# A change to a kernel

A Trainium2 kernel in Tile for eight cores. Each change is traced through the code before it is run; then its result is given, and at the end why.

## The inputs

From the reference program:

~~~python
D_MODEL = 2048
BATCH = 1
SEQ = 256
DEPTH = 1
GLA_HEADS = 4
GLA_DK = D_MODEL // 2 // GLA_HEADS
GLA_DV = D_MODEL // GLA_HEADS
GLA_QK_W = GLA_HEADS * GLA_DK
GLA_V_W = GLA_HEADS * GLA_DV
GLA_LOWRANK = 16
GLA_GATE_NORM = 16.0
GLA_CHUNK = 64
DIL_PATTERNS = ((128, 1), (512, 4), (2048, 16))
DIL_SLOTS = 8
DIL_HEAD_DIM = 128
DIL_W = DIL_SLOTS * DIL_HEAD_DIM
DIL_STEPS = 128
DIL_BLOCK = 128
N_DIL_HEADS = len(DIL_PATTERNS) * DIL_SLOTS
REL_BUCKETS = 32
REL_MAX_DIST = 2048
D_FF = -(-8 * D_MODEL // (3 * 256)) * 256
RMS_EPS = 1e-6
NEG_INF = -1e30
D_IN = 2 * GLA_QK_W + 2 * GLA_V_W + GLA_LOWRANK + 3 * len(DIL_PATTERNS) * DIL_W + 2 * D_MODEL
kernel_name = "hybrid_gla_dilated_gated_merge"
_first_inputs = setup_float32
_narrow_inputs = setup_float32
~~~

The reference program's inputs, by name, type and shape, before any split over the cores:

~~~text
x: bfloat16 [1, 256, 2048]
attn_norm: bfloat16 [1, 2048]
w_in: bfloat16 [1, 2048, 19472]
w_gk_up: bfloat16 [1, 16, 1024]
b_gk: bfloat16 [1, 1024]
gla_norm: bfloat16 [1, 512]
b_gate: bfloat16 [1, 4096]
w_branch_gla: bfloat16 [1, 2048, 2048]
w_branch_dil: bfloat16 [1, 1024, 2048]
w_out: bfloat16 [1, 2048, 2048]
ffn_norm: bfloat16 [1, 2048]
w_ffn_in: bfloat16 [1, 2048, 11264]
w_ffn_out: bfloat16 [1, 5632, 2048]
rel_bias: bfloat16 [32, 24]
final_norm: bfloat16 [2048]
~~~

## The kernel

This version passes the check below.

~~~python
import math
import ml_dtypes
import numpy as np
import concourse.bass as bass
from concourse import mybir
from concourse.replica_groups import get_cc_xor_peer_info
BF = mybir.dt.bfloat16
F32 = mybir.dt.float32
U8 = mybir.dt.uint8
ACTF = mybir.ActivationFunctionType
ALU = mybir.AluOpType
AX = mybir.AxisListType
PE = mybir.EngineType.PE
ENG = {PE, mybir.EngineType.DVE, mybir.EngineType.Activation, mybir.EngineType.Pool}
ALL = ("core_a", "core_b", "hbm")
HEAD = ("core_a", "core_b")
D = 2048
NK = D // 128
FF = 5632
FC = FF // 8
EPS = 1e-6
NEG = -1e30
OFF_K, OFF_V, OFF_G, OFF_LR, OFF_DIL = 1024, 2048, 4096, 6144, 6160
OFF_GA = OFF_DIL + 9 * 1024
OFF_GB = OFF_GA + 2048
DILS = (1, 4, 16)
def input_shard_spec():
    return {
        "w_gk_up": (None, None, HEAD),
        "b_gk": (None, HEAD),
        "gla_norm": (None, "hbm"),
        "w_branch_gla": (None, None, ALL),
        "w_branch_dil": (None, None, ALL),
        "w_out": (None, None, ALL),
        "ffn_norm": (None, ALL),
        "w_ffn_out": (None, None, ALL),
        "final_norm": (ALL,),
    }
def _bucket(dist):
    max_exact = 16
    d = np.maximum(dist, 1).astype(np.float64)
    large = max_exact + (np.log(d / max_exact) / math.log(2048 / max_exact) * 16).astype(np.int64)
    large = np.minimum(large, 31)
    return np.where(dist < max_exact, dist, large).astype(np.int32)
NB = [min(128 * d, 256) // d + 1 for d in DILS]
NB0 = [sum(NB[:g]) for g in range(4)]
def _onehot():
    t = np.zeros((32, NB0[3]), np.float32)
    for g, dil in enumerate(DILS):
        dist = np.arange(NB[g]) * dil
        t[_bucket(dist), NB0[g] + np.arange(NB[g])] = 1.0
    return t.astype(ml_dtypes.bfloat16)
def kernel(tc, ins, outs):
    nc = tc.nc
    out = outs[0]
    V, S, G, T, SY = nc.vector, nc.scalar, nc.gpsimd, nc.tensor, nc.sync
    pid = nc.partition_id()
    hd = pid // 2
    w_in = ins["w_in"][0].rearrange("(k p) c -> p k c", p=128)
    w_fi = ins["w_ffn_in"][0].rearrange("(k p) (t c) -> p k t c", p=128, t=2)
    x_in = ins["x"][0].rearrange("(t p) c -> p t c", p=128)
    c_onehot = nc.inline_tensor(_onehot(), name="c_onehot")
    jj, ii = np.meshgrid(np.arange(128), np.arange(128), indexing="ij")
    am = ((jj <= ii) & (jj // 64 == ii // 64)).astype(np.uint8)
    c_am = nc.inline_tensor(np.concatenate([am, am], 1), name="c_am")
    qsc = np.ones((8, 128), np.float32)
    qsc[[0, 3, 6]] = 128.0**-0.5
    c_qs = nc.inline_tensor(qsc, name="c_qs")
    bt_dram = nc.dram_tensor("bt_dram", [1, 1536], BF)
    from contextlib import ExitStack
    sync_dep = mybir.DependencyInfo(mybir.DependencyClass.Sync, mybir.DependencyReason.SCHED_ONLY)
    wq = []
    def wload(out_ap, in_ap, depth=3):
        ins_ = SY.dma_start(out=out_ap, in_=in_ap)
        wq.append(ins_.ins)
        while hold:
            tc.add_manual_dep(ins_.ins, hold.pop().name, sync_dep, reason="held until the exchange is out")
        if depth and len(wq) > depth:
            tc.add_manual_dep(ins_.ins, wq[-1 - depth].name, sync_dep, reason="bounded prefetch")
    hold = []
    def gate_after(i):
        hold.append(i.ins)
    def split(pool, col, name):
        n = col.shape[-1]
        hl = pool.tile([128, 2, n], BF, name=name)
        G.tensor_copy(hl[:, 0, :], col[:])
        G.tensor_tensor(hl[:, 1, :], col[:], hl[:, 0, :], ALU.subtract)
        return hl
    def spread(ps_ap, hl, t):
        n = hl.shape[1]
        for v in range(n):
            T.matmul(ps_ap, lhsT=hl[:, v, t : t + 1].to_broadcast([128, 128]), rhs=idb[:], start=v == 0, stop=v == n - 1)
    fl = lambda ap: ap.rearrange("p a b -> p (a b)")
    GRP = [list(range(8))]
    HS = [slice(0, 128), slice(128, 256)]
    es = ExitStack()
    with es:
        P = es.enter_context(tc.sbuf_pool(name="persist", bufs=1))
        WR = es.enter_context(tc.sbuf_pool(name="wreg", bufs=1))
        PS = es.enter_context(tc.psum_pool(name="ps", bufs=1))
        def psum(shape, dt=F32, tag="mm", name=None):
            return PS.tile(shape, dt, name=name or tag, tag=tag, bufs={"mm": 3, "att": 3, "sc": 1}[tag])
        wQ = WR.tile([128, NK, 256], BF, name="wQ", offset=0)
        wD = WR.tile([128, NK, 1152], BF, name="wD", offset=8192)
        xr = WR.tile([128, 2, D], BF, name="xr", offset=47104)
        wV = WR.tile([128, NK, 256], BF, name="wV", offset=55296)
        wGo = WR.tile([128, NK, 256], BF, name="wGo", offset=63488)
        wF = WR.tile([128, NK, 2 * FC + 64], BF, name="wF", offset=0)
        wX = WR.tile([128, 8, 6, 256], BF, name="wX", offset=47104)
        wG = P.tile([128, NK, 512], BF, name="wG")
        wBd = P.tile([128, 8, 256], BF, name="wBd")
        wBg = P.tile([128, NK, 256], BF, name="wBg")
        wO = P.tile([128, NK, 256], BF, name="wO")
        idb = P.tile([128, 128], BF, name="idb")
        vecT = P.tile([128, 32], F32, name="vecT")
        halfb = P.tile([128, 4], F32, name="halfb")
        hgla = P.tile([128, 2], F32, name="hgla")
        hffn = P.tile([128, 2], F32, name="hffn")
        mhalf = P.tile([128, 2], F32, name="mhalf")
        ones_bf = P.tile([128, 1], BF, name="ones_bf")
        gfin = P.tile([128, 256], BF, name="gfin")
        xT = P.tile([128, 2, 256], F32, name="xT")
        xTg = P.tile([128, 2, 256], F32, name="xTg")
        tgate = P.tile([128, 4, 256], BF, name="tgate")
        t1 = P.tile([128, 2, 256], F32, name="t1")
        x1b = P.tile([128, 2, 256], BF, name="x1b")
        stats_all = P.tile([128, 8, 2], F32, name="stats_all")
        lr_all = P.tile([128, 256], BF, name="lr_all")
        qk2 = P.tile([128, 2, 2, 256], BF, name="qk2")
        m_buf = [P.tile([128, 8, 2, 128], BF, name=f"m_buf{h}") for h in range(2)]
        rx = P.tile([128, 8, 256], BF, name="rx")
        od_all = P.tile([128, 8, 256], BF, name="od_all")
        og_all = [P.tile([128, 8, 2, 128], BF, name=f"og_all{h}") for h in range(2)]
        sq_all = [P.tile([128, 9], F32, name=f"sq_all{h}") for h in range(2)]
        m_all = [t[:] for t in m_buf]
        x1_all = og_all
        cc1 = tc.collective(
            replica_groups=GRP,
            sems=17,
            shared_outs=[stats_all[:], lr_all[:], qk2[:], rx[:], od_all[:]] + m_all + [t[:] for t in og_all] + [t[:, 0:8] for t in sq_all],
        )
        def sender(cc):
            sems = list(cc.sems)
            def send(dst, src, pat, how="repeat"):
                sm = sems.pop(0)
                cc.remote_dma_broadcast_einops(dst, src, remote_sem=sm, **{how: pat})
                cc.wait_inc(sm, 16, acquire=[dst])
            def part(dst, src, pat, sm):
                sm = sm or sems.pop(0)
                cc.remote_dma_broadcast_einops(dst, src, remote_sem=sm, repeat=pat)
                return sm
            send.part = part
            send.take = lambda: sems.pop(0)
            return send
        with tc.sbuf_pool(name="temps", bufs=1) as A, cc1 as cc, tc.manual_schedule(engines=ENG):
            send = sender(cc)
            hT = A.tile([128, NK, 256], BF, name="hT")
            f2k = lambda name, shape: A.tile(shape, F32, name=name, tag="f2k", bufs=5)
            warm = A.tile([128, 128], BF, name="warm")
            V.memset(warm[:], 0.5)
            pw = psum([128, 128], tag="sc")
            def keep_warm(n):
                for _ in range(n):
                    T.matmul(pw[:], lhsT=warm[:], rhs=warm[:], start=True, stop=True)
            def x_load(q, ts=slice(0, 2), eng=SY):
                eng.dma_start(out=xr[:, ts, q * 512 : q * 512 + 512], in_=x_in[:, ts, q * 512 : q * 512 + 512])
            def col_load(dst, base, n, step, depth=3):
                for k0 in range(0, NK, step):
                    ks = slice(k0, k0 + step)
                    wload(dst[:, ks, :], w_in[:, ks, bass.ds(base, n)], depth)
            G.memset(idb[:], 0.0)
            G.affine_select(out=idb[:], in_=idb[:], compare_op=ALU.not_equal, fill=1.0, base=0, pattern=[[-1, 128]], channel_multiplier=1)
            def q_load(k0, n):
                ks = slice(k0, k0 + n)
                wload(wQ[:, ks, :], w_in[:, ks, bass.ds((pid % 2) * 1024 + hd * 256, 256)], 0)
            x_load(0, slice(0, 1))
            x_load(0, slice(1, 2), S)
            x_load(1)
            vecA = A.tile([16, 128], BF, name="vecA")
            S.dma_start(out=vecA[:], in_=ins["attn_norm"][0].rearrange("(r c) -> r c", c=128))
            x_load(2, eng=S)
            wact = A.tile([128, 1], BF, name="wact")
            S.copy(wact[:], warm[:, 0:1])
            q_load(0, 2)
            q_load(2, 2)
            q_load(4, 4)
            x_load(3, slice(0, 1))
            x_load(3, slice(1, 2))
            for k0 in range(8, 16, 2):
                q_load(k0, 2)
            wlr = A.tile([128, 2, 16], BF, name="wlr")
            SY.dma_start(out=wlr[:], in_=w_in[:, bass.ds(pid * 2, 2), OFF_LR : OFF_LR + 16])
            wgk = A.tile([128, 256], BF, name="wgk")
            for c0 in range(0, 1024, 256):
                col_load(wD[:, :, c0 : c0 + 256], pid * 1024 + OFF_DIL + c0, 256, 8 if c0 else 4, 3 if c0 else 5)
                if c0 == 0:
                    SY.dma_start(out=wgk[:], in_=ins["w_gk_up"][0].unsqueeze(0).to_broadcast([8, 16, 256]))
            col_load(wD[:, :, 1024:1152], pid * 128 + OFF_DIL + 8 * 1024, 128, 8)
            col_load(wV, pid * 256 + OFF_V, 256, 16)
            col_load(wGo, pid * 256 + OFF_G, 256, 16)
            G.memset(mhalf[:], -0.5)
            G.memset(ones_bf[:], 1.0)
            for t_ in sq_all:
                G.memset(t_[:, 8:9], EPS)
            scm = f2k("scm", [128, 8, 64])
            G.memset(scm[:], 1.0)
            G.memset(scm[:, :, 0:1], 0.0)
            keep_warm(18)
            def norm_cols():
                pv = psum([128, 16], BF, tag="sc")
                T.transpose(pv[:], vecA[:], idb[0:16, 0:16])
                V.tensor_copy(vecT[:, 0:16], pv[:])
            def x_transpose(q4, mid=None):
                kts = (q4 * 4, q4 * 4 + 2)
                pts = [psum([128, 2, 256], BF, tag={6: "att", 8: "sc"}.get(kt, "mm")) for kt in kts]
                def pair(kt, pt, t):
                    for j in range(2):
                        T.transpose(pt[:, j, t * 128 : t * 128 + 128], xr[:, t, (kt + j) * 128 : (kt + j) * 128 + 128], idb[:])
                if q4 in (0, 3):
                    for t in range(2):
                        for kt, pt in zip(kts, pts):
                            pair(kt, pt, t)
                        if q4 == 0 and t == 0:
                            keep_warm(2)
                    if q4 == 0:
                        keep_warm(2)
                        norm_cols()
                for kt, pt in zip(kts, pts):
                    if q4 in (1, 2):
                        for t in range(2):
                            pair(kt, pt, t)
                    if mid and kt % 4 == 0:
                        mid()
                    if kt % 4 == 0:
                        evac = V.tensor_tensor(hT[:, kt : kt + 2, :], pt[:], vecT[:, kt : kt + 2].unsqueeze(2).to_broadcast([128, 2, 256]), ALU.mult)
                    else:
                        for j in range(2):
                            S.activation(hT[:, kt + j, :], pt[:, j, :], ACTF.Copy, scale=vecT[:, kt + j : kt + j + 1])
                return evac
            def proj(ps_ap, wt, ks=range(NK)):
                first = None
                for kt in ks:
                    mi = T.matmul(ps_ap, lhsT=wt(kt), rhs=hT[:, kt, :], start=kt == 0, stop=kt == NK - 1)
                    first = first or mi
                return first
            def proj_tok(ps_ap, t, wt):
                for kt in range(NK):
                    T.matmul(ps_ap, lhsT=hT[:, kt, t * 128 : t * 128 + 128], rhs=wt(kt), start=kt == 0, stop=kt == NK - 1)
            pq = [psum([128, 256], tag="att") for _ in range(2)]
            def qk(ks):
                for d in range(2):
                    proj(pq[d][:], lambda kt: wQ[:, kt, d * 128 : d * 128 + 128], ks)
            x_transpose(0)
            xi = x_transpose(1)
            qs = A.tile([128, 1], F32, name="qs")
            qi = G.dma_start(out=qs[:], in_=c_qs[bass.ds(pid, 1), :].rearrange("a p -> p a"))
            rbt = A.tile([32, 3], BF, name="rbt")
            rbv = ins["rel_bias"].rearrange("b (g s) -> b g s", s=8)
            G.dma_start(out=rbt[:].unsqueeze(2), in_=rbv[:, :, bass.ds(pid, 1)])
            onehot = A.tile([32, NB0[3]], BF, name="onehot")
            G.dma_start(out=onehot[:], in_=c_onehot[:, :])
            vecs = A.tile([10, 128], BF, name="vecs")
            G.dma_start(out=vecs[8:10, :], in_=ins["b_gk"][0].rearrange("(r c) -> r c", c=128))
            G.dma_start(out=vecs[0:2, :], in_=ins["gla_norm"][0].rearrange("(r c) -> r c", c=128))
            G.dma_start(out=vecs[2:4, :], in_=ins["ffn_norm"][0].rearrange("(r c) -> r c", c=128))
            bgv = ins["b_gate"][0].rearrange("(t r c) -> t r c", t=2, c=128)
            G.dma_start(out=vecs[4:6, :], in_=bgv[0, bass.ds(pid * 2, 2), :])
            G.dma_start(out=vecs[6:8, :], in_=bgv[1, bass.ds(pid * 2, 2), :])
            tc.add_manual_dep(qi.ins, xi.ins.name, sync_dep, reason="behind the first loads")
            x_transpose(2, lambda: qk(range(0, 2)))
            for k0 in (2, 4, 6):
                qk(range(k0, k0 + 2))
            x_transpose(3)
            qk(range(8, 12))
            hown = A.tile([128, 2, 256], BF, name="hown")
            V.tensor_copy(hown[:], hT[:, bass.ds(pid * 2, 2), :])
            ss = A.tile([128, 2], F32, name="ss")
            junk = A.tile([128, 8, 256], BF, name="junk", tag="u4")
            junk2 = A.tile([128, 8, 256], BF, name="junk2", tag="z4")
            S.activation(fl(junk[:]), xr[:, 0, :], ACTF.Square, scale=D**-0.5, accum_out=ss[:, 0:1])
            V.scalar_tensor_tensor(fl(junk2[:]), xr[:, 1, :], 1.0 / D, xr[:, 1, :], ALU.mult, ALU.mult, accum_out=ss[:, 1:2])
            rs = A.tile([128, 2], F32, name="rs")
            V.tensor_scalar(ss[:], ss[:], EPS, None, ALU.add)
            G.tensor_tensor(rs[:], ss[:], mhalf[:], ALU.pow)
            rs_hl = split(A, rs, "rs_hl")
            qk(range(12, 16))
            plr = psum([16, 256], tag="att")
            for j in range(2):
                T.matmul(plr[:], lhsT=wlr[:, j, :], rhs=hown[:, j, :], start=j == 0, stop=j == 1)
            lr = A.tile([16, 256], BF, name="lr")
            V.tensor_copy(lr[:], plr[:])
            send(lr_all[:], lr[:], "R p f -> S (R p) f")
            amask = A.tile([128, 2, 128], U8, name="amask")
            G.dma_start(out=fl(amask[:]), in_=c_am[:, :])
            us = A.tile([128, 8, 256], BF, name="us", tag="u4")
            def unit_out(i, pd):
                V.tensor_tensor(us[:, i, :], pd[:], rbxd[:], ALU.mult)
            def unit(i):
                pd = psum([128, 256])
                proj(pd[:], lambda kt: wD[:, kt, i * 128 : i * 128 + 128])
                unit_out(i, pd)
            pd2 = [psum([128, 256]) for _ in range(2)]
            for ks in (range(0, 4), range(4, 8), range(8, 12), range(12, 16)):
                for i in range(2):
                    proj(pd2[i][:], lambda kt: wD[:, kt, i * 128 : i * 128 + 128], ks)
            prx = psum([128, 2, 128], tag="sc")
            for t in range(2):
                spread(prx[:, t, :], rs_hl, t)
            rbx = A.tile([128, 1, 256], F32, name="rbx")
            V.tensor_copy(rbx[:, 0, :], fl(prx[:]))
            rbxd = A.tile([128, 256], F32, name="rbxd")
            V.tensor_scalar(rbxd[:], rbx[:, 0, :], qs[:, 0:1], None, ALU.mult)
            rbx2 = rbx[:].to_broadcast([128, 2, 256])
            qk_sb = A.tile([128, 2, 256], BF, name="qk_sb")
            for d in range(2):
                V.tensor_tensor(qk_sb[:, d, :], pq[d][:], rbx[:, 0, :], ALU.mult)
            V.tensor_copy(qk2[:, bass.ds(pid % 2, 1)].rearrange("p a b c -> p (a b) c"), qk_sb[:])
            qk_sem = send.take()
            for arm in tc.SwitchCoreId([mybir.EngineType.Pool], n=128):
                peer = get_cc_xor_peer_info(arm.logical, 1, node_id_4=arm.node_id_4)
                cc.remote_dma(
                    qk2[:, arm.logical % 2],
                    qk_sb[:],
                    remote_sem=qk_sem,
                    pid=peer.peer_pid,
                    routing_id=peer.peer_routing_id,
                    dma_engine_mask=peer.peer_dma_mask,
                )
            cc.wait_inc(qk_sem, 16, acquire=[qk2[:]])
            for i in range(2):
                unit_out(i, pd2[i])
            brow = A.tile([1, 3, 512], BF, name="brow")
            G.memset(brow[:], NEG)
            pr = psum([1, NB0[3]], tag="att")
            for g in range(3):
                T.matmul(pr[:, NB0[g] : NB0[g + 1]], lhsT=rbt[:, g : g + 1], rhs=onehot[:, NB0[g] : NB0[g + 1]], start=True, stop=True)
            for g, dil in enumerate(DILS):
                V.tensor_copy(brow[:, g, 127 : 128 + (NB[g] - 1) * dil : dil], pr[:, NB0[g] : NB0[g + 1]])
            G.dma_start(out=bt_dram[:, :], in_=fl(brow[:]))
            BT = A.tile([128, 3, 256], BF, name="BT")
            G.dma_start(out=BT[:], in_=bass.AP(bt_dram, 0, [[1, 128], [512, 3], [1, 256]]))
            unit(2)
            pv2 = psum([128, 10], BF, tag="sc")
            T.transpose(pv2[:], vecs[:], idb[0:10, 0:10])
            S.copy(vecT[:, 16:26], pv2[:])
            G.tensor_scalar(halfb[:], vecT[:, 20:24], 0.5, None, ALU.mult)
            G.tensor_scalar(hgla[:], vecT[:, 16:18], 0.5, None, ALU.mult)
            G.tensor_scalar(hffn[:], vecT[:, 18:20], 0.5, None, ALU.mult)
            pg = psum([128, 2, 256], tag="att")
            for d in range(2):
                T.matmul(pg[:, d, :], lhsT=wgk[:, d * 128 : d * 128 + 128], rhs=lr_all[:], start=True, stop=True)
            gl = f2k("gl", [128, 2, 256])
            V.tensor_tensor(gl[:], pg[:], rbx2, ALU.mult)
            t_abs = f2k("t_abs", [128, 512])
            for d in range(2):
                S.activation(t_abs[:, d * 256 : d * 256 + 256], gl[:, d, :], ACTF.Abs, bias=vecT[:, 24 + d : 25 + d])
            S.activation(t_abs[:], t_abs[:], ACTF.Exp, scale=-1.0)
            S.activation(t_abs[:], t_abs[:], ACTF.Ln, bias=1.0)
            for d in range(2):
                V.tensor_scalar(gl[:, d, :], gl[:, d, :], vecT[:, 24 + d : 25 + d], 0.0, ALU.add, ALU.min)
            unit(3)
            V.tensor_tensor(t_abs[:], fl(gl[:]), t_abs[:], ALU.subtract)
            bcum = f2k("bcum", [128, 512])
            V.tensor_tensor_scan(bcum[:], fl(scm[:]), t_abs[:], 0.0, ALU.mult, ALU.add)
            eb = f2k("eb", [128, 2, 256])
            S.activation(fl(eb[:]), bcum[:], ACTF.Exp, scale=1.0 / 16)
            enb = f2k("enb", [128, 2, 256])
            S.activation(fl(enb[:]), bcum[:], ACTF.Exp, scale=-1.0 / 16)
            unit(4)
            qe = A.tile([128, 2, 256], BF, name="qe")
            V.scalar_tensor_tensor(qe[:], qk2[:, 0:1].rearrange("p a b c -> p (a b) c"), 1.0 / 16, eb[:], ALU.mult, ALU.mult)
            unit(5)
            ke = A.tile([128, 2, 256], BF, name="ke")
            V.tensor_tensor(ke[:], qk2[:, 1:2].rearrange("p a b c -> p (a b) c"), enb[:], ALU.mult)
            kte = A.tile([128, 8, 64], BF, name="kte")
            ebc = eb[:].rearrange("p d (c i) -> p (d c) i", i=64)
            V.tensor_tensor(kte[:], ke[:].rearrange("p d (c i) -> p (d c) i", i=64), ebc[:, :, 63:64].to_broadcast([128, 8, 64]), ALU.mult)
            unit(6)
            unit(7)
            send(rx[:], us[:], "R p S f -> S p R f", "rearrange")
            vd = A.tile([128, 2, 3, 128], BF, name="vd")
            for t in range(2):
                pd8 = psum([128, 128])
                proj_tok(pd8[:], t, lambda kt: wD[:, kt, 1024:1152])
                vi = S.activation(vd[:, t, 2, :], pd8[:], ACTF.Copy, scale=rs[:, t : t + 1])
                if t == 0:
                    gate_after(vi)
            xo = A.tile([128, 2, 256], BF, name="xo")
            V.tensor_copy(xo[:], xr[:, :, bass.ds(pid * 256, 256)])
            for j, base in enumerate((OFF_GA, OFF_GB)):
                col_load(wG[:, :, j * 256 : j * 256 + 256], pid * 256 + base, 256, 8)
            for hk in range(2):
                ks = slice(hk * 8, hk * 8 + 8)
                wload(wBg[:, ks], ins["w_branch_gla"][0].rearrange("(k p) c -> p k c", p=128)[:, ks])
            wload(wBd[:], ins["w_branch_dil"][0].rearrange("(k p) c -> p k c", p=128))
            for hk in range(2):
                ks = slice(hk * 8, hk * 8 + 8)
                wload(wO[:, ks], ins["w_out"][0].rearrange("(k p) c -> p k c", p=128)[:, ks])
            def first_f(t_, k4):
                ks = slice(k4, k4 + 4)
                wload(wF[:, ks, t_ * 768 : t_ * 768 + 256], w_fi[:, ks, t_, bass.ds(pid * FC, 256)], 5)
            for t_ in range(2):
                first_f(t_, 0)
            ktT = A.tile([128, 2, 256], BF, name="ktT")
            pkt = psum([128, 2, 256], BF, tag="att")
            ktef = kte[:].rearrange("p (d c) i -> p d (c i)", d=2)
            for t in range(2):
                for d in range(2):
                    T.transpose(pkt[:, t, d * 128 : d * 128 + 128], ktef[:, d, t * 128 : t * 128 + 128], idb[:])
            S.copy(fl(ktT[:]), fl(pkt[:]))
            att = A.tile([128, 2, 128], BF, name="att")
            G.memset(att[:], 0.0)
            pa = psum([128, 2, 128], tag="att")
            for t in range(2):
                for d in range(2):
                    T.matmul(pa[:, t, :], lhsT=ke[:, d, t * 128 : t * 128 + 128], rhs=qe[:, d, t * 128 : t * 128 + 128], start=d == 0, stop=d == 1)
            V.copy_predicated(att[:], amask[:], pa[:])
            v_sb = A.tile([128, 2, 256], BF, name="v_sb")
            for t in range(2):
                pvv = psum([128, 256])
                proj_tok(pvv[:], t, lambda kt: wV[:, kt, :])
                S.activation(v_sb[:, t, :], pvv[:], ACTF.Copy, scale=rs[:, t : t + 1])
            p_n = [None, None]
            def scores(qi, tag):
                nj = 128 * (qi + 1)
                psc = psum([128, 4, 256] if qi else [128, 3, 128], tag=tag)
                for g in range(3):
                    T.matmul(psc[:, g, 0:nj], lhsT=rx[:, 3 * g, qi * 128 : qi * 128 + 128], rhs=rx[:, 3 * g + 1, 0:nj], start=True, stop=True)
                return psc
            def biased(qi, psc):
                nj = 128 * (qi + 1)
                sbt = A.tile([128, 4, 256], F32, name=f"sb{qi}", tag=("u4", "z4")[qi])
                sb = sbt[:, 0:3, 0:nj]
                V.tensor_tensor(sb, psc[:, 0:3, 0:nj], BT[:, :, nj - 1 :: -1] if nj < 256 else BT[:, :, ::-1], ALU.add)
                return sb
            def softmax(qi, sb):
                nj = 128 * (qi + 1)
                mx = A.tile([128, 1], F32, name=f"mx{qi}")
                V.tensor_reduce(mx[:], sb, AX.XY, ALU.max, negate=True)
                pe_ = A.tile([128, 3, nj], BF, name=f"p{qi}")
                ls = A.tile([128, 1], F32, name=f"ls{qi}")
                S.activation(pe_[:], sb, ACTF.Exp, bias=mx[:], accum_out=ls[:])
                return pe_, ls
            def normalise(qi, pe_, ls):
                rl = A.tile([128, 1], F32, name=f"rl{qi}")
                V.reciprocal(rl[:], ls[:])
                V.tensor_scalar(fl(pe_[:]), fl(pe_[:]), rl[:], None, ALU.mult)
                p_n[qi] = pe_
            St = A.tile([128, 3, 2, 256], BF, name="St")
            def state_mm(c):
                t, r0 = c // 2, (c % 2) * 64
                pst = psum([128, 2, 256], tag="att")
                for d in range(2):
                    T.matmul(
                        pst[:, d, :],
                        lhsT=ktT[r0 : r0 + 64, t, d * 128 : d * 128 + 128],
                        rhs=v_sb[r0 : r0 + 64, t, :],
                        start=True,
                        stop=True,
                    )
                return pst
            def state_acc(c, pst):
                if c == 0:
                    S.copy(fl(St[:, 0]), fl(pst[:]))
                else:
                    for d in range(2):
                        V.scalar_tensor_tensor(St[:, c, d], St[:, c - 1, d], ebc[:, d * 4 + c, 63:64], pst[:, d], ALU.mult, ALU.add)
            psc1 = scores(1, "sc")
            psc0 = scores(0, "mm")
            pst = [state_mm(c) for c in range(3)]
            state_acc(0, pst[0])
            sb1 = biased(1, psc1)
            for c in (1, 2):
                state_acc(c, pst[c])
            sm1 = softmax(1, sb1)
            pgo = psum([128, 2, 256])
            proj(pgo[:, 0, :], lambda kt: wGo[:, kt, 0:128])
            pvt = psum([128, 2, 2, 128], BF, tag="att")
            for g in range(2):
                for t in range(2):
                    T.transpose(pvt[:, t, g, :], rx[:, 3 * g + 2, t * 128 : t * 128 + 128], idb[:])
            S.copy(vd[:, :, 0:2, :], pvt[:])
            po = [psum([128, 2, 128], tag="att") for _ in range(2)]
            sqo = A.tile([128, 2, 2, 128], BF, name="sqo")
            for t in range(2):
                for vt in range(2):
                    c0 = 2 * t
                    T.matmul(po[t][:, vt, :], lhsT=v_sb[:, t, vt * 128 : vt * 128 + 128], rhs=att[:, t, :], start=True, stop=False)
                    for c in (c0, c0 + 1):
                        if c == 0:
                            continue
                        for d in range(2):
                            T.matmul(
                                po[t][:, vt, (c % 2) * 64 : (c % 2) * 64 + 64],
                                lhsT=St[:, c - 1, d, vt * 128 : vt * 128 + 128],
                                rhs=qe[:, d, c * 64 : c * 64 + 64],
                                start=False,
                                stop=c == c0 + 1 and d == 1,
                            )
                S.activation(fl(sqo[:, t]), fl(po[t][:]), ACTF.Square, scale=512.0**-0.5)
            sm0 = softmax(0, biased(0, psc0))
            normalise(1, *sm1)
            normalise(0, *sm0)
            proj(pgo[:, 1, :], lambda kt: wGo[:, kt, 128:256])
            pss = psum([128, 2], tag="att")
            for t in range(2):
                for vt in range(2):
                    T.matmul(pss[:, t : t + 1], lhsT=sqo[:, t, vt, :], rhs=ones_bf[:], start=vt == 0, stop=vt == 1)
            st = A.tile([128, 2], F32, name="st")
            V.tensor_copy(st[:], pss[:])
            send(stats_all[:], st[:], "R p f -> S p R f")
            pga = [None, None]
            def gate_mm(j, ct, ks=range(NK)):
                if ct == 0 and ks[0] == 0:
                    pga[j] = psum([128, 2, 256], name=f"pga{j}")
                return proj(pga[j][:, ct, :], lambda kt: wG[:, kt, j * 256 + ct * 128 : 128 + j * 256 + ct * 128], ks)
            gate_mm(1, 0, range(0, 8))
            ppt = psum([128, 9, 128], BF, tag="sc")
            pT = A.tile([128, 9, 128], BF, name="pT")
            for g in range(3):
                for jt in range(2):
                    T.transpose(ppt[:, 3 + g * 2 + jt, :], p_n[1][:, g, jt * 128 : jt * 128 + 128], idb[:])
            for g in range(3):
                T.transpose(ppt[:, g, :], p_n[0][:, g, :], idb[:])
            V.tensor_copy(fl(pT[:]), fl(ppt[:]))
            ug = f2k("ug", [128, 2, 256])
            V.tensor_tensor(ug[:], pgo[:], rbx2, ALU.mult)
            tg = A.tile([128, 2, 256], BF, name="tg")
            S.activation(fl(tg[:]), fl(ug[:]), ACTF.Tanh, scale=0.5)
            def late_f(t_, k4):
                ks = slice(k4, k4 + 4)
                wload(wF[:, ks, t_ * 768 + 256 : t_ * 768 + 704], w_fi[:, ks, t_, bass.ds(pid * FC + 256, 448)])
            def gate_out(j):
                uga = f2k("uga", [128, 2, 256])
                V.tensor_tensor(uga[:], pga[j][:], rbx2, ALU.mult)
                for ct in range(2):
                    S.activation(tgate[:, 2 * j + ct, :], uga[:, ct, :], ACTF.Tanh, scale=0.5, bias=halfb[:, 2 * j + ct : 2 * j + ct + 1])
            gate_mm(1, 0, range(8, 16))
            st2 = A.tile([128, 2, 1], F32, name="st2")
            hp = stats_all[:, bass.ds(hd * 2, 2), :].rearrange("p r t -> p t r")
            V.tensor_reduce(st2[:], hp, AX.X, ALU.add)
            rg = A.tile([128, 1, 2], BF, name="rg")
            st3 = A.tile([128, 2], F32, name="st3")
            V.tensor_scalar(st3[:], st2[:, :, 0], EPS, None, ALU.add)
            G.tensor_tensor(rg[:, 0, :], st3[:], mhalf[:], ALU.pow)
            sg = ug
            V.scalar_tensor_tensor(fl(sg[:]), fl(tg[:]), 1.0, fl(ug[:]), ALU.add, ALU.mult)
            og1 = f2k("og1", [128, 2, 256])
            for t in range(2):
                for vt in range(2):
                    V.scalar_tensor_tensor(
                        og1[:, vt, t * 128 : t * 128 + 128], po[t][:, vt, :], hgla[:, vt : vt + 1], sg[:, vt, t * 128 : t * 128 + 128], ALU.mult, ALU.mult
                    )
            pod = psum([128, 256], tag="sc")
            for g in range(3):
                for jt in range(2):
                    T.matmul(pod[:, 128:256], lhsT=vd[:, jt, g, :], rhs=pT[:, 3 + g * 2 + jt, :], start=g == 0 and jt == 0, stop=g == 2 and jt == 1)
            for g in range(3):
                T.matmul(pod[:, 0:128], lhsT=vd[:, 0, g, :], rhs=pT[:, g, :], start=g == 0, stop=g == 2)
            od = A.tile([128, 256], BF, name="od")
            S.copy(od[:], pod[:])
            send(od_all[:], od[:], "R p f -> S p R f")
            gate_mm(1, 1)
            px = psum([128, 2, 256], BF, tag="att")
            for ct in range(2):
                for t in range(2):
                    T.transpose(px[:, ct, t * 128 : t * 128 + 128], xo[:, t, ct * 128 : ct * 128 + 128], idb[:])
            gate_mm(0, 0, range(0, 8))
            prb = psum([128, 2, 128], tag="sc")
            for t in range(2):
                spread(prb[:, t, :], rg, t)
            for t in range(2):
                og = A.tile([128, 2, 128], BF, name=f"og{t}")
                oi = V.tensor_tensor(og[:], og1[:, :, HS[t]], prb[:, t : t + 1, :].to_broadcast([128, 2, 128]), ALU.mult)
                send(og_all[t][:], og[:], "R p v f -> S p R v f")
            gate_after(oi)
            for t_, k4 in ((0, 4), (1, 4), (0, 8), (1, 8)):
                first_f(t_, k4)
            gate_out(1)
            S.copy(fl(xT[:]), fl(px[:]))
            gate_mm(0, 0, range(8, 16))
            gate_mm(0, 1)
            gate_out(0)
            for ct in range(2):
                S.activation(xTg[:, ct, :], xT[:, ct, :], ACTF.Copy, scale=vecT[:, 18 + ct : 19 + ct])
            def branch_dil(h):
                pb = psum([128, 2, 128], tag="att")
                for ct in range(2):
                    for k in range(8):
                        T.matmul(pb[:, ct, :], lhsT=wBd[:, k, ct * 128 : ct * 128 + 128], rhs=od_all[:, k, HS[h]], start=k == 0, stop=k == 7)
                V.scalar_tensor_tensor(t1[:, :, HS[h]], tgate[:, 2:4, HS[h]], 1.0, pb[:], ALU.add, ALU.mult)
            def branch_gla(h):
                t2 = A.tile([128, 2, 128], F32, name=f"t2{h}")
                mm = A.tile([128, 2, 128], BF, name=f"mm{h}")
                for ct in range(2):
                    pb = psum([128, 128])
                    for k in range(16):
                        T.matmul(pb[:], lhsT=wBg[:, k, ct * 128 : ct * 128 + 128], rhs=og_all[h][:, k // 2, k % 2, :], start=k == 0, stop=k == 15)
                    V.scalar_tensor_tensor(t2[:, ct, :], tgate[:, ct, HS[h]], 1.0, pb[:], ALU.add, ALU.mult)
                    mi = V.tensor_tensor(mm[:, ct, :], t1[:, ct, HS[h]], t2[:, ct, :], ALU.add)
                    c = slice(ct, ct + 1)
                    send(m_all[h][:, :, c, :], mm[:, c, :], "R p v f -> S p R v f")
                gate_after(mi)
                first_f(h, 12)
            branch_dil(0)
            branch_gla(0)
            branch_dil(1)
            branch_gla(1)
            x1qs = []
            def x1_stats(h):
                pq1 = psum([128, 1], tag="att")
                for ct in range(2):
                    T.matmul(pq1[:], lhsT=x1qs[h][:, ct, :], rhs=ones_bf[:], start=ct == 0, stop=ct == 1)
                q1 = A.tile([128, 1], F32, name=f"q1{h}")
                qi = V.tensor_copy(q1[:], pq1[:])
                send(sq_all[h][:, 0:8].unsqueeze(2), q1[:], "R p f -> S p R f")
                return qi
            for h in range(2):
                pbs = [psum([128, 128], tag=tag) for tag in ("mm", "att")]
                x1f = A.tile([128, 2, 128], F32, name=f"x1f{h}")
                xg = A.tile([128, 2, 128], BF, name=f"xg{h}")
                def wo_mm(ct, v):
                    for r in range(8):
                        T.matmul(
                            pbs[ct][:],
                            lhsT=wO[:, 2 * r + v, ct * 128 : ct * 128 + 128],
                            rhs=m_all[h][:, r, v, :],
                            start=v == 0 and r == 0,
                            stop=v == 1 and r == 7,
                        )
                def x1_out(ct):
                    return V.scalar_tensor_tensor(xg[:, ct, :], pbs[ct][:], hffn[:, ct : ct + 1], xTg[:, ct, HS[h]], ALU.mult, ALU.add)
                if h == 0:
                    for ct in range(2):
                        wo_mm(ct, 0)
                        wo_mm(ct, 1)
                        xi = x1_out(ct)
                        send(x1_all[h][:, :, ct : ct + 1, :], xg[:, ct : ct + 1, :], "R p v f -> S p R v f")
                else:
                    for v in range(2):
                        wo_mm(0, v)
                        wo_mm(1, v)
                    x1_stats(0)
                    for ct in range(2):
                        xi = x1_out(ct)
                    send(x1_all[h][:], xg[:], "R p v f -> S p R v f")
                gate_after(xi)
                for ct in range(2):
                    V.scalar_tensor_tensor(x1f[:, ct, :], pbs[ct][:], 0.5, xT[:, ct, HS[h]], ALU.mult, ALU.add)
                x1q = A.tile([128, 2, 128], BF, name=f"x1q{h}")
                S.activation(fl(x1q[:]), fl(x1f[:]), ACTF.Square, scale=D**-0.5)
                S.copy(x1b[:, :, HS[h]], x1f[:])
                x1qs.append(x1q)
                if h == 0:
                    late_f(0, 0)
                else:
                    late_f(0, 4)
            KO = [2 * r + v for v in range(2) for r in range(8)]
            def ffn_mm(h, j, mid=None):
                pgu = psum([128, 2, 128], tag="att" if j == 5 else "mm")
                for q in range(2 if j < 5 else 1):
                    c0 = q * 768 + j * 128
                    for k in KO:
                        T.matmul(pgu[:, q, :], lhsT=wF[:, k, c0 : c0 + 128], rhs=x1_all[h][:, k // 2, k % 2, :], start=k == KO[0], stop=k == KO[-1])
                        if mid and q and k == KO[7]:
                            mid()
                return pgu
            def ffn_rstd(h):
                r2 = P.tile([128, 1], F32, name=f"r2{h}")
                V.tensor_reduce(r2[:], sq_all[h][:], AX.X, ALU.add)
                r3 = P.tile([128, 1, 1], BF, name=f"r3{h}")
                G.tensor_tensor(r3[:, 0, :], r2[:], mhalf[:, 0:1], ALU.pow)
                return r3
            pgu00 = ffn_mm(0, 0, lambda: gate_after(x1_stats(1)))
            for t_ in range(2):
                for k4 in (0, 4, 8, 12):
                    if t_ or k4 > 4:
                        late_f(t_, k4)
            wfo = ins["w_ffn_out"][0]
            left = wfo.rearrange("(a b q) c -> b q a c", b=2, q=FC)
            for r in range(8):
                if r == 6:
                    for b in range(2):
                        wload(wX[b * 64 : b * 64 + 64, 0:4, 5, :], left[b, 640:704])
                wload(wX[:, r, 0:5, :], wfo[r * FC : r * FC + 640, :].rearrange("(j p) c -> p j c", p=128))
            wload(gfin[:], ins["final_norm"][:].partition_broadcast(128))
            r3s = [ffn_rstd(h) for h in range(2)]
        with tc.sbuf_pool(name="ffn", bufs=1, reuse_waits="tile") as Fp:
            hA = [Fp.tile([128, 8, 2, 128], BF, name=f"hA{h}") for h in range(2)]
            hB = [Fp.tile([128, 8, 2, 128], BF, name=f"hB{h}") for h in range(2)]
            hC = [Fp.tile([128, 8, 128], BF, name=f"hC{h}") for h in range(2)]
            h5 = Fp.tile([128, 8, 128], BF, name="h5")
            x2_all = [Fp.tile([128, 8 * (2 * h + 1) + 1], F32, name=f"x2s{h}") for h in range(2)]
            y_out = [Fp.tile([128, 8, 256], BF, name=f"y_out{h}") for h in range(2)]
            y_all = [Fp.tile([128, 8, 256], BF, name=f"y_all{h}") for h in range(2)]
            cc2 = tc.collective(
                replica_groups=GRP,
                sems=11,
                shared_outs=[t[:] for t in hA + hB + hC + [h5]] + [t[:, 0 : 8 * (2 * h + 1)] for h, t in enumerate(x2_all)] + [t[:] for t in y_all],
                stream="ffn",
            )
            with cc2 as cc, tc.manual_schedule(engines=ENG):
                send = sender(cc)
                def ffn_rb(h):
                    prs = psum([128, 128], tag="att")
                    spread(prs[:], r3s[h], 0)
                    rb = Fp.tile([128, 1, 128], F32, name=f"rb{h}")
                    S.copy(rb[:, 0, :], prs[:])
                    return rb
                def ffn_act(h, pgu, hf_ap, left=False):
                    rb = rbs[h]
                    u = Fp.tile([128, 2, 128], F32, name="u", bufs=2)
                    th = Fp.tile([128, 128], F32, name="th", bufs=2)
                    o = slice(0, 128)
                    if left:
                        o = slice(64 * h, 64 * h + 64)
                        for q in range(2):
                            i = slice(64 * q, 64 * q + 64)
                            V.tensor_tensor(u[o, q, :], pgu[i, 0, :], rb[i, 0, :], ALU.mult)
                    else:
                        V.tensor_tensor(u[:], pgu[:], rb[:].to_broadcast([128, 2, 128]), ALU.mult)
                    S.activation(th[o], u[o, 0, :], ACTF.Tanh, scale=0.5)
                    V.scalar_tensor_tensor(th[o], th[o], 1.0, u[o, 0, :], ALU.add, ALU.mult)
                    V.scalar_tensor_tensor(hf_ap[o], th[o], 0.5, u[o, 1, :], ALU.mult, ALU.mult)
                hfA = [Fp.tile([128, 2, 128], BF, name=f"hfA{h}") for h in range(2)]
                hfB = [Fp.tile([128, 3, 128], BF, name=f"hfB{h}") for h in range(2)]
                hf5 = Fp.tile([128, 128], BF, name="hf5")
                hp = [Fp.tile([128, 4, 128], BF, name=f"hp{h}") for h in range(2)]
                def pack_left(h):
                    src = h5[h * 64 : h * 64 + 64].rearrange("p (a b) f -> p a b f", b=2)
                    for b in range(2):
                        G.tensor_copy(hp[h][b * 64 : b * 64 + 64, :, :], src[:, :, b, :])
                def put_a(h, j, pgu):
                    ffn_act(h, pgu, hfA[h][:, j, :])
                    if j:
                        send(hA[h][:], hfA[h][:], "R p v f -> S p R v f")
                pgu01 = ffn_mm(0, 1)
                rbs = [ffn_rb(0), None]
                put_a(0, 0, pgu00)
                pgu10 = ffn_mm(1, 0)
                put_a(0, 1, pgu01)
                rbs[1] = ffn_rb(1)
                put_a(1, 0, pgu10)
                put_a(1, 1, ffn_mm(1, 1))
                def half_mm(h, j, q):
                    pg1 = psum([128, 128], tag=("mm", "att")[(h + j + q) % 2])
                    c0 = q * 768 + j * 128
                    for k in KO:
                        T.matmul(pg1[:], lhsT=wF[:, k, c0 : c0 + 128], rhs=x1_all[h][:, k // 2, k % 2, :], start=k == KO[0], stop=k == KO[-1])
                    return pg1
                sgs = [Fp.tile([128, 3, 128], F32, name=f"sg{h}") for h in range(2)]
                for h in range(2):
                    for j in range(3):
                        pg1 = half_mm(h, 2 + j, 0)
                        u = Fp.tile([128, 128], F32, name="ug", bufs=2)
                        th = Fp.tile([128, 128], F32, name="thg", bufs=2)
                        V.tensor_tensor(u[:], pg1[:], rbs[h][:, 0, :], ALU.mult)
                        S.activation(th[:], u[:], ACTF.Tanh, scale=0.5)
                        V.scalar_tensor_tensor(th[:], th[:], 1.0, u[:], ALU.add, ALU.mult)
                        V.scalar_tensor_tensor(sgs[h][:, j, :], th[:], 0.5, rbs[h][:, 0, :], ALU.mult, ALU.mult)
                def up(h, j):
                    pu1 = half_mm(h, 2 + j, 1)
                    V.tensor_tensor(hfB[h][:, j, :], pu1[:], sgs[h][:, j, :], ALU.mult)
                    if j == 1:
                        send(hB[h][:], hfB[h][:, 0:2, :], "R p v f -> S p R v f")
                    if j == 2:
                        send(hC[h][:], hfB[h][:, 2, :], "R p f -> S p R f")
                S.copy(wF[:, :, 704:768], wF[:, :, 1408:1472])
                for j in range(3):
                    up(0, j)
                up(1, 0)
                for h in range(2):
                    ffn_act(h, ffn_mm(h, 5), hf5, True)
                send(h5[:], hf5[:], "R p f -> S p R f")
                for j in range(1, 3):
                    up(1, j)
                def h_src(h, r, j):
                    if j < 4:
                        return (hA, hB)[j // 2][h][:, r, j % 2, :]
                    return (hC if j == 4 else hp)[h][:, r, :]
                def out_begin(h, c0, n):
                    pf = psum([128, n], name=f"pf{h}{c0}")
                    for c in range(c0, c0 + n, 128):
                        e = min(c + 128, c0 + n)
                        ct, o = c // 128, c % 128
                        T.matmul(
                            pf[:, c - c0 : e - c0], lhsT=x1b[:, ct, HS[h]], rhs=idb[:, o : o + e - c], start=c == c0, stop=False, skip_group_check=True
                        )
                    return pf
                def out_mm(pf, h, c0, n, rj, end=False):
                    for r, j in rj:
                        T.matmul(pf[:], lhsT=h_src(h, r, j), rhs=wX[:, r, j, c0 : c0 + n], start=False, stop=end and (r, j) == rj[-1], skip_group_check=True)
                def tail_send(h, q, c0, n, pf, s2, last):
                    jk = Fp.tile([128, n], BF, name=f"jk{h}{q}")
                    ji = S.activation(jk[:], pf[:], ACTF.Square, scale=D**-0.5, accum_out=s2[:, q : q + 1])
                    xw = Fp.tile([128, n], BF, name=f"xw{h}{q}")
                    if last:
                        send(x2_all[h][:, 0 : 8 * (2 * h + 1)].rearrange("p (r f) -> p r f", r=8), s2[:], "R p f -> S p R f")
                    V.tensor_tensor(xw[:], pf[:], gfin[:, c0 : c0 + n], ALU.mult)
                    if h and last:
                        for o in late_out:
                            tc.add_manual_dep(o, ji.ins.name, sync_dep, reason="held until the exchange is out")
                    y_sem[0] = send.part(y_all[h][:, :, c0 : c0 + n], xw[:], "R p f -> S p R f", y_sem[0] if q else None)
                    if last:
                        cc.wait_inc(y_sem[0], 16 * (q + 1), acquire=[y_all[h][:]])
                late_out = []
                y_sem = [None]
                def out_rstd(h):
                    r2 = Fp.tile([128, 1], F32, name=f"e2{h}")
                    V.tensor_reduce(r2[:], x2_all[h][:], AX.X, ALU.add)
                    r3 = Fp.tile([128, 1], F32, name=f"e3{h}")
                    S.activation(r2[:], r2[:], ACTF.Sqrt)
                    V.reciprocal(r3[:], r2[:])
                    return r3
                def finish(h, r3, pieces):
                    for a, b in pieces:
                        y = fl(y_all[h][:, a:b, :])
                        o = fl(y_out[h][:, a:b, :])
                        V.tensor_scalar(o, y, r3[:], None, ALU.mult)
                        oi = SY.dma_start(out=out[0, HS[h], a * 256 : b * 256], in_=o)
                        if h == 0:
                            late_out.append(oi.ins)
                for h in range(2):
                    G.memset(x2_all[h][:, 8 * (2 * h + 1) : 8 * (2 * h + 1) + 1], EPS)
                s20 = Fp.tile([128, 1], F32, name="s20")
                s21 = Fp.tile([128, 3], F32, name="s21")
                for h in range(2):
                    pack_left(h)
                sqw = Fp.tile([128, 1], F32, name="sqw")
                S.activation(sqw[:], mhalf[:, 0:1], ACTF.Sqrt, scale=-1.0)
                PC = ((0, 128), (128, 64), (192, 64))
                pf0 = out_begin(0, 0, 256)
                out_mm(pf0, 0, 0, 256, [(r, j) for r in range(6) for j in range(5)])
                pf1 = out_begin(1, 0, 128)
                early = [(r, j) for j in range(5) for r in range(6)]
                late = [(r, j) for r in (6, 7) for j in range(5)]
                left = [(r, 5) for r in range(4)]
                out_mm(pf1, 1, 0, 128, early)
                out_mm(pf0, 0, 0, 256, left + late, True)
                tail_send(0, 0, 0, 256, pf0, s20, True)
                for q, (c0, n) in enumerate(PC):
                    pf = out_begin(1, c0, n) if q else pf1
                    out_mm(pf, 1, c0, n, (early if q else []) + left + late, True)
                    if q == 0:
                        r30 = out_rstd(0)
                    tail_send(1, q, c0, n, pf, s21, q == 2)
                    if q == 1:
                        finish(0, r30, ((0, 2), (2, 5)))
                finish(0, r30, ((5, 8),))
                finish(1, out_rstd(1), ((0, 2), (2, 5), (5, 8)))
~~~

## The check

Each version is built for the chip and then run in the instruction-level simulator with its race detector on. The run must end, and the outputs must be finite and agree with the reference within bounds. A version can fail by a data race, a semaphore race, a deadlock, NaN or inf, wrong values, a read of memory that it has not written, or a refusal by the build. The simulator fills memory that was never written with NaN and refuses most reads of bytes that still belong to an earlier tile. Tile gives a tile its slot at its first write; tiles of one tag take their slots in the order in which the code first writes them, while other ready work may be reordered; a deadlock over slots is found when the kernel is built.

## Change 1, to the kernel above

~~~diff
--- before.py
+++ after.py
@@ -175,7 +175,8 @@
                 wload(wQ[:, ks, :], w_in[:, ks, bass.ds((pid % 2) * 1024 + hd * 256, 256)], 0)
             x_load(0, slice(0, 1))
             x_load(0, slice(1, 2), S)
-            x_load(1)
+            x_load(1, slice(0, 1))
+            x_load(1, slice(1, 2))
             vecA = A.tile([16, 128], BF, name="vecA")
             S.dma_start(out=vecA[:], in_=ins["attn_norm"][0].rearrange("(r c) -> r c", c=128))
             x_load(2, eng=S)
@@ -183,7 +184,8 @@
             S.copy(wact[:], warm[:, 0:1])
             q_load(0, 2)
             q_load(2, 2)
-            q_load(4, 4)
+            q_load(4, 2)
+            q_load(6, 2)
             x_load(3, slice(0, 1))
             x_load(3, slice(1, 2))
             for k0 in range(8, 16, 2):
@@ -216,17 +218,16 @@
                 def pair(kt, pt, t):
                     for j in range(2):
                         T.transpose(pt[:, j, t * 128 : t * 128 + 128], xr[:, t, (kt + j) * 128 : (kt + j) * 128 + 128], idb[:])
-                if q4 in (0, 3):
+                if q4 != 2:
                     for t in range(2):
                         for kt, pt in zip(kts, pts):
                             pair(kt, pt, t)
                         if q4 == 0 and t == 0:
                             keep_warm(2)
-                    if q4 == 0:
-                        keep_warm(2)
-                        norm_cols()
+                        if q4 == 1 and t == 0:
+                            norm_cols()
                 for kt, pt in zip(kts, pts):
-                    if q4 in (1, 2):
+                    if q4 == 2:
                         for t in range(2):
                             pair(kt, pt, t)
                     if mid and kt % 4 == 0:
@@ -389,13 +390,9 @@
             V.tensor_copy(xo[:], xr[:, :, bass.ds(pid * 256, 256)])
             for j, base in enumerate((OFF_GA, OFF_GB)):
                 col_load(wG[:, :, j * 256 : j * 256 + 256], pid * 256 + base, 256, 8)
-            for hk in range(2):
-                ks = slice(hk * 8, hk * 8 + 8)
-                wload(wBg[:, ks], ins["w_branch_gla"][0].rearrange("(k p) c -> p k c", p=128)[:, ks])
+            wload(wBg[:], ins["w_branch_gla"][0].rearrange("(k p) c -> p k c", p=128))
             wload(wBd[:], ins["w_branch_dil"][0].rearrange("(k p) c -> p k c", p=128))
-            for hk in range(2):
-                ks = slice(hk * 8, hk * 8 + 8)
-                wload(wO[:, ks], ins["w_out"][0].rearrange("(k p) c -> p k c", p=128)[:, ks])
+            wload(wO[:], ins["w_out"][0].rearrange("(k p) c -> p k c", p=128))
             def first_f(t_, k4):
                 ks = slice(k4, k4 + 4)
                 wload(wF[:, ks, t_ * 768 : t_ * 768 + 256], w_fi[:, ks, t_, bass.ds(pid * FC, 256)], 5)
~~~

### Trace

1. The hunks in order.
 - Hunk 1: `x_load(1)` becomes two loads on SY, one per `ts` slice. It touches `xr` columns 512:1024.
 - Hunk 2: `q_load(4, 4)` becomes `q_load(4, 2)` and `q_load(6, 2)`. It touches `wQ` slices 4:6 and 6:8, and adds one entry to `wq`.
 - Hunk 3: in `x_transpose`, the t-outer order now covers `q4` 0, 1 and 3. The second `keep_warm(2)` is gone. `norm_cols()` moves from `q4 == 0` to `q4 == 1 and t == 0`. It touches PSUM tags "sc", "mm" and "att", and `vecT[:, 0:16]`.
 - Hunk 4: the `wBg` and `wO` loads are each one DMA instead of two. It touches `wq`, `hold` and the persist tiles.

2. Hunk 1. `x_load(1, slice(0, 1))` writes `xr[:, 0:1, 512:1024]` from `x_in[:, 0:1, 512:1024]`, and the second call writes `xr[:, 1:2, 512:1024]`. Together they equal the former region, with 128 partitions and 1024 bytes per partition each. Are all readers still covered? The transposes of kt 4..7 read `xr[:, t, 512:1024]` and depend on the DMA that wrote the half they read. Tile tracks those accesses and generates the semaphores, so the split only makes the dependency finer. Both source and destination are legal for a plain SY DMA. Closed by `xr[:, ts, q * 512 : q * 512 + 512]`.

3. Hunk 2. `q_load` uses `ks = slice(k0, k0 + n)`. Calls (4,2) and (6,2) write 4:6 and 6:8. The neighbours are 0:2, 2:4, then 8:10 to 14:16, so all sixteen slices are still written once. Each call passes depth 0, so it adds no prefetch edge of its own. `wq` grows from eight to nine entries before the `wD` loads, whose first calls use depth 5. `len(wq) > 5` is true either way, and `wq[-1 - 5]` names an earlier DMA on the same queue. Here that edge cannot form a cycle, since the `wQ` load it names waits for nothing that comes later. Nothing is found here.

4. Hunk 4. `wload(wBg[:], ...)` has shape [128, 16, 256] on both sides, as does `wO`. The source rearrange `"(k p) c -> p k c"` gives 16 values of k for 2048 rows. Descriptors: 128 partitions over 16 engines is 8 partitions each, with 16 runs of 512 bytes, so 128 data descriptors per engine. That is far under the 65,535 limit the Trainium skill's DMA page gives for SP queues. `hold` was filled by `gate_after(vi)` and is emptied by the first following `wload`, a `wG` load, which is untouched. Depth 3 still points backwards on the list. The readers of `wBg` and `wO` are the branch and output matmuls, all after the load in the code. It closes.

5. Hunk 3, PSUM first. At `q4 == 1` the kts are (4, 6), and the tag dictionary gives kt 4 "mm" and kt 6 "att". The pool has 3 "mm" slots, 3 "att" and 1 "sc". kt 0, 2 and 4 take the three "mm" slots, kt 6 takes one "att", and `pq` takes two "att" at its first writes later. Does the t-outer order need more at once than is available? Both tiles of `q4 == 1` are first written before either is evacuated, but they occupy the third "mm" and an "att", both free. `pv` takes "sc" after `pw`, whose last writer is now the `keep_warm(2)` at `q4 == 0, t == 0`, with no `pw` access after that. kt 8 takes "sc" later, after `V.tensor_copy(vecT[:, 0:16], pv[:])` reads `pv`. No slot cycle shows.

6. Hunk 3, the transposes. For `q4 == 1` the order is (t0: kt 4, 6), `norm_cols`, (t1: kt 4, 6). The body that follows has `if q4 == 2`, so `pair` does not run twice. For `q4 == 2` the pairs still run in the per-kt loop, ahead of `mid()`. Every region of `pt` is written before its evacuation.

7. Hunk 3, the moved write. Who writes `vecT[:, 0:16]` before its first read? The only writer is `V.tensor_copy(vecT[:, 0:16], pv[:])` in `norm_cols`. The other `vecT` write is `S.copy(vecT[:, 16:26], pv2[:])`, much later and on other columns. No memset of `vecT` is printed.

8. The calls by hand. `x_transpose(0)` has q4 = 0 and kts (0, 2).
 - t = 0: pairs for kt 0 and 2, then `keep_warm(2)`. The test `q4 == 1 and t == 0` is false.
 - t = 1: pairs for kt 0 and 2, and nothing more.
 - Evacuation, kt 0: `kt % 4 == 0`, so V runs `tensor_tensor(hT[:, 0:2, :], pt[:], vecT[:, 0:2]..., ALU.mult)`.
 - Evacuation, kt 2: S runs `activation(hT[:, 2, :], ..., scale=vecT[:, 2:3])` and then the same with `vecT[:, 3:4]`.

 Before the change, `norm_cols()` ran in this call ahead of the evacuation loop. Now it has not run, because the first call that reaches it is `x_transpose(1)`, at t = 0.

9. Can the scheduler put the write ahead of these reads? The V read in `x_transpose(0)` stands before the V copy in `norm_cols` in the code. Tile records dependencies from the access history in code order, so the later copy is a write after a read. It must wait for the V read and for the two S reads, which pins the copy behind them. The block also runs under `tc.manual_schedule(engines=ENG)` with DVE included. So on every schedule `vecT[:, 0:4]` is read before any byte of `vecT` is written.

10. The form of the failure. `vecT` is a persist tile that takes its slot at its first write, which now comes after its first reads. The reads therefore touch a tile that has never been written. If they were let through, the NaN fill would enter `hT[:, 0:4, :]`, then every projection, and so the outputs. The first event is the read itself. A cycle in which the V read waits for a slot that the V copy behind it would provide is conceivable, but the printed lines do not show such a wait.

11. Remaining places. For `q4` 1, 2 and 3 the reads of `vecT[:, 4:16]` follow `norm_cols` in the code, and `vecA` is loaded on S before that. `x_transpose(3)` keeps its order. The removed `keep_warm(2)` wrote only `pw`, which nothing reads.

12. Weighing. Hunks 1, 2 and 4 are equivalent regroupings. Hunk 3 moves the only producer of the norm columns behind their first consumers, at kt 0..3, and that holds on every schedule. The forecast is a failure by reading memory never written, with NaN on the way as the second way it may be reported, and a refusal or slot deadlock at build less likely.

Verdict before the run: it reads memory that it has not written, or goes out of bounds (chance of passing: 3 in 100).

### Result

The version read memory that it had not written, or went out of bounds.

~~~text
concourse.bass_interp.WorkerFailure: Worker process crashed during simulation: 1 (exit code 1), 2 (exit code 1), 3 (exit code 1), 4 (exit code 1), 5 (exit code 1), 6 (exit code 1), 7 (exit code 1), 8 (exit code 1)
Worker 1 raised RuntimeError: Attempt to read data for sbuf tensor vecT_122 (id: 18) accessed memory that's uninitialized
(The other workers' errors are in this exception's `raised`, and on stderr.)
~~~

## Trying a fix

Steps 7 to 9 found it: the refused read of `vecT_122`, reported by Worker 1, is the `vecT[:, 0:2]` or `vecT[:, 2:4]` read of `x_transpose(0)`. `norm_cols()` must be called before that call's evacuation loop, which an end at `q4 == 0`, `t == 1` supplies.

~~~diff
--- before.py
+++ after.py
@@ -225,5 +225,5 @@
                         if q4 == 0 and t == 0:
                             keep_warm(2)
-                        if q4 == 1 and t == 0:
+                        if q4 == 0 and t == 1:
                             norm_cols()
                 for kt, pt in zip(kts, pts):
~~~

`vecT[:, 0:16]` is now written once, before every read of it. `pv` takes the one "sc" slot after the last `keep_warm`, and kt 8 takes it after the copy out of `pv`. Kt 4 and kt 6 still find the third "mm" slot and an "att" slot free in the t-outer order. The split and merged loads cover the same regions. The remaining risk is a fault elsewhere that the early stop hid, and it looks small. Chance of passing: 94 in 100.

The patched version passed the check.

The run confirms that `norm_cols()` in `x_transpose(0)`, ahead of the evacuation loop, ends the refused read; the patched version was not run on a chip. This is a cure and adds no order beyond what the passing kernel had. It gives up the move of `norm_cols()` into `x_transpose(1)`. The t-outer order and the dropped `keep_warm(2)` stay, though neither they nor the load hunks were tested alone.

## Why change 1 failed

The check's rule on memory never written decides it: the producer has to stand before the first consumer in the code. In the passing kernel, `if q4 == 0:` with `norm_cols()` ahead of the evacuation loop protected these lines.

A chip would be harmed too (not run): by the code, leftover SBUF bytes would scale `hT[:, 0:4, :]`, which feeds the sums over `NK`, with nothing to raise an error.

The trace in hindsight. Steps 7, 8 and 9 decided it, and they hold.

Step 3 says "`wq` grows from eight to nine entries"; counted from the code, the `q_load` calls give seven before the change (k0 of 0, 2, 4, 8, 10, 12, 14) and eight after it. Its conclusion stands, because `len(wq) > 5` holds for both.

Step 10 left open a wait for a slot that would block the build. The first result settles that: the program was built and stopped in simulation, at a refused read and not at a NaN report. The patched version then passed with the split loads, the merged loads and the t-outer order in place, so no second fault showed behind the first.

To carry over. When a helper that fills a shared tile is moved to a later trip of a function called several times, run the trips by hand and check that nothing ahead of the helper's new place reads bytes of that tile that only the helper fills.
